# A change to a kernel

A Trainium2 kernel in Tile. Each change is traced through the code before it is run; then its result is given, and at the end why.

## The inputs

From the reference program:

~~~python
D_MODEL = 1024
BATCH = 1
SEQ = 256
DEPTH = 1
D_FF = 2816
A_HEADS = 8
A_HEAD_DIM = 64
A_WIDTH = A_HEADS * A_HEAD_DIM
MOBA_BLOCK = 256
MOBA_TOPK = 3
Q_CHUNK = 64
G_GROUPS = 8
G_CHUNK = 128
G_WIDTH = 512
G_GROUP_DIM = G_WIDTH // G_GROUPS
IN_WIDTH = 3 * A_WIDTH + 2 * G_WIDTH
N_BRANCHES = 2
EPS = 1e-6
kernel_name = "hybrid_moba_gmlp_macaron_block"
_drawn_inputs = setup_inputs
def setup_inputs(seed: int = 0) -> dict:
    key = jax.random.key(seed)
    ks = jax.random.split(key, 24)
    L, D = DEPTH, D_MODEL
    def w(k, shape, fan_in, mult=1.0):
        return jax.random.normal(k, shape, jnp.float32) * (mult * fan_in ** -0.5)
    def gain(k, shape):
        return 1.0 + 0.05 * jax.random.normal(k, shape, jnp.float32)
    def bias(k, shape, s=0.02):
        return s * jax.random.normal(k, shape, jnp.float32)
    return {
        "x": jax.random.normal(ks[0], (BATCH, SEQ, D), jnp.float32),
        "ffn1_norm": gain(ks[1], (L, D)),
        "ffn1_w_gate": w(ks[2], (L, D, D_FF), D),
        "ffn1_w_up": w(ks[3], (L, D, D_FF), D),
        "ffn1_w_down": w(ks[4], (L, D_FF, D), D_FF),
        "mix_norm": gain(ks[5], (L, D)),
        "w_in": w(ks[6], (L, D, IN_WIDTH), D),
        "gmlp_ln_g": gain(ks[7], (L, G_WIDTH)),
        "gmlp_ln_b": bias(ks[8], (L, G_WIDTH)),
        "gmlp_w_s": w(ks[9], (L, G_GROUPS, G_CHUNK, G_CHUNK), G_CHUNK, 0.5),
        "gmlp_b_s": 1.0 + bias(ks[10], (L, G_GROUPS, G_CHUNK), 0.05),
        "w_branch_attn": w(ks[11], (L, A_WIDTH, D), A_WIDTH),
        "w_branch_gmlp": w(ks[12], (L, G_WIDTH, D), G_WIDTH),
        "w_gate": w(ks[13], (L, D, N_BRANCHES * D), D),
        "b_gate": bias(ks[14], (L, N_BRANCHES * D)),
        "w_out": w(ks[15], (L, D, D), D),
        "ffn2_norm": gain(ks[16], (L, D)),
        "ffn2_w_gate": w(ks[17], (L, D, D_FF), D),
        "ffn2_w_up": w(ks[18], (L, D, D_FF), D),
        "ffn2_w_down": w(ks[19], (L, D_FF, D), D_FF),
        "final_norm": gain(ks[20], (D,)),
    }
def setup_inputs(seed=0):
    import zlib
    import numpy as np
    out = dict(_drawn_inputs(seed))
    spreads = {}
    factors = {'gmlp_ln_g': 8.0,
     'gmlp_ln_b': 34.678,
     'gmlp_b_s': 3.592,
     'b_gate': 8.0,
     'ffn2_norm': 3.061}
    for name, (base, spread) in spreads.items():
        noise = np.random.default_rng([zlib.crc32(name.encode()), seed]).standard_normal(out[name].shape)
        drawn = base * np.exp(spread * noise) if base else spread * noise
        out[name] = __import__('jax').numpy.asarray(drawn.astype(out[name].dtype))
    for name, factor in factors.items():
        out[name] = (out[name] * factor).astype(out[name].dtype)
    return out
~~~

## The kernel

This version passes the check below.

~~~python
from contextlib import ExitStack
import numpy as np
import concourse.bass as bass
import concourse.tile as tile
from concourse import mybir
from concourse._compat import with_exitstack
from concourse.masks import make_identity
F32 = mybir.dt.float32
F32R = mybir.dt.float32r
BF16 = mybir.dt.bfloat16
AF = mybir.ActivationFunctionType
ALU = mybir.AluOpType
AX = mybir.AxisListType
PSUM = bass.MemoryType.PSUM
P = 128
D = 1024
S = 256
NT = S // P
DFF = 2816
KB = D // P
FB = DFF // P
HEADS = 8
HD = 64
AW = HEADS * HD
GG = 8
GW = 512
EPS = 1e-6
UC = 256
CH = 256
NC = DFF // CH
FIRST = 2
RING = 5
RAW = 7
DEEP = RING - 1
ALONE = RING - 2
PAIRED = RING - 3
SEVEN = (0, 2, 4, 6)
REST = [k for k in range(FB) if k // 2 not in SEVEN]
PLAIN = len(REST) // 2
WARM = 17
@with_exitstack
def block_kernel(ctx, tc, t, out):
    nc = tc.nc
    consts = ctx.enter_context(tc.tile_pool(name="consts", bufs=1))
    rawp = ctx.enter_context(tc.tile_pool(name="rawp", bufs=RAW))
    sump = ctx.enter_context(tc.tile_pool(name="sump", bufs=2))
    wp = ctx.enter_context(tc.tile_pool(name="wp", bufs=RING))
    act = ctx.enter_context(tc.tile_pool(name="act", bufs=1))
    tmp = ctx.enter_context(tc.tile_pool(name="tmp", bufs=2))
    small = ctx.enter_context(tc.tile_pool(name="small", bufs=4))
    psum = ctx.enter_context(tc.tile_pool(name="psum", bufs=8, space=PSUM))
    dram = ctx.enter_context(tc.tile_pool(name="dram", bufs=1, space=bass.MemoryType.DRAM))
    def bank(name):
        return psum.tile([P, 512], F32, tag="ps", name=name)
    def by_32(x):
        return x.rearrange("p (q t) -> p q t", t=32)
    def h_block(c):
        return h[:, c // 4, :, c % 4 * 32:(c % 4 + 1) * 32]
    ROW = S + 2 * CH
    front = act.tile([P, 2 * FB * S], F32, tag="aT", name="front")
    def load_front(queue, k, end, c0=0, c1=ROW):
        a, b = KB * (k + c0 > 0) + k * ROW + c0, KB + (end - 1) * ROW + c1
        queue.dma_start(front[:, a:b], t["first"][:, a:b])
    load_front(nc.sync, 0, 1, 0, S + CH)
    load_front(nc.scalar, 0, 1, S + CH, ROW)
    load_front(nc.sync, 1, 2)
    ident = consts.tile([P, P], F32, name="ident")
    make_identity(nc, ident)
    nhalf = consts.tile([P, 1], F32, name="nhalf")
    nc.vector.memset(nhalf, -0.5)
    eps = consts.tile([P, 1], F32, name="eps")
    nc.vector.memset(eps, EPS)
    ones = consts.tile([P, P], F32R, name="ones")
    nc.scalar.activation(ones, ident, AF.Identity, scale=0.0, bias=1.0)
    warm = small.tile([P, 1], F32, tag="warm", name="warm", bufs=1)
    nc.scalar.activation(warm, nhalf, AF.Silu)
    zeros = act.tile([P, S], BF16, tag="ws", name="zeros")
    nc.vector.memset(zeros, 0.0)
    wps = bank("warm")
    for i in range(WARM):
        nc.tensor.matmul(wps[:, :S], zeros[:, :P], zeros, start=True, stop=True)
    units = []
    def add_units(name, n):
        first = len(units)
        units.extend((name, i) for i in range(n))
        return first
    f1 = add_units("f1", 2 * NC)
    f1d = []
    for n in range(PLAIN):
        if n < len(SEVEN):
            f1d.append((len(units), n))
            units.extend([("f1s", n, "single"), ("f1s", n, "sums")])
        f1d.append((len(units), None))
        units.append(("f1d", n))
    mq, mk, mgv = (len(units) + i for i in range(3))
    units.extend((name, i) for i in range(2) for name in ("q", "k", "gv"))
    mu, mv = (add_units(name, 2) for name in ("u", "v"))
    mg = add_units("gate", 8)
    mb = len(units)
    units.extend([("bg", 0), ("ba", 0), ("bg", 1), ("ba", 1)])
    mo = add_units("out", 4)
    f2 = add_units("f2", 2 * NC)
    f2d = []
    for i in range(FB // 2):
        f2d.append(len(units))
        units.extend([("f2d", i, "single"), ("f2d", i, "sums")] if i in SEVEN else [("f2d", i)])
    def kind(i):
        return units[i][2] if len(units[i]) > 2 else None
    parts, raws = {}, {}
    fetched, done_to = [2 * FIRST], [2 * FIRST]
    hold = [None]
    def unit_tile(i):
        a, b = t[units[i][0]].shape[2:]
        shape = {"single": [P, 3, 2, 512], "sums": [P, 4, 2, 512]}.get(kind(i), [P, a, 2, b])
        parts[i] = wp.tile(shape, F32R, tag="w", name=f"w{i}")
    def half(i, hf):
        a = t[units[i][0]].shape[2]
        return slice(hf * a // 2, (hf + 1) * a // 2)
    def fetch_to(n):
        while fetched[0] < min(n, hold[0] or n, 2 * len(units)):
            i, hf = divmod(fetched[0], 2)
            fetched[0] += 1
            if kind(i) == "sums":
                continue
            name, u = units[i][:2]
            _, p, a, b = t[name].shape
            raws[i, hf] = rawp.tile([P, a // 2, b], F32, tag="raw", name=f"raw{i}_{hf}")
            nc.sync.dma_start(raws[i, hf], t[name][u][:, half(i, hf), :])
    def split_half(later=False):
        i, hf = divmod(done_to[0], 2)
        if hf == 0:
            unit_tile(i)
        fetch_to(done_to[0] + RAW)
        done_to[0] += 1
        if kind(i):
            return quarters(i, hf)
        w, sl = parts[i], half(i, hf)
        return split(w[:, sl, 0, :], w[:, sl, 1, :], raws.pop((i, hf)), later)
    def quarters(i, hf):
        w = parts[i]
        if kind(i) == "single":
            r = raws[i, hf].rearrange("p one (n c) -> p (one n) c", c=512)
            r, to = (r, w[:, 1:3]) if hf else (r[:, :1], w[:, :1])
        else:
            if hf == 0:
                (a, b), (c, d) = ([r[:, 0, n:n + 512] for n in (0, 512)] for r in [raws.pop((i - 1, k)) for k in range(2)])
                for k in range(2):
                    raws[i, k] = sump.tile([P, 2, 512], F32, tag="sum", name=f"sum{i}_{k}")
                first, second = raws[i, 0], raws[i, 1]
                nc.vector.tensor_add(first[:, 0], a, b)
                nc.vector.tensor_add(first[:, 1], b, d)
                nc.vector.tensor_add(second[:, 0], first[:, 0], d)
                nc.vector.tensor_add(second[:, 1], second[:, 0], c)
            r, to = raws.pop((i, hf)), w[:, 2 * hf:2 * hf + 2]
        return split(to[:, :, 0, :], to[:, :, 1, :], r)
    def split_to(n):
        while done_to[0] < 2 * min(n, len(units)):
            split_half()
        fetch_to(done_to[0] + RAW)
    def unit(i, ahead=PAIRED):
        split_to(i + 1 + ahead)
        return parts[i]
    def mm_high(ps, st, both, first, last):
        nc.tensor.matmul(ps, st, both.rearrange("p two n -> p (two n)"), start=first, stop=last)
    def mm_low(ps, st, both):
        n = both.shape[-1]
        nc.tensor.matmul(ps[:, n:], st, both[:, 0, :], start=False, stop=False)
    def by_passes(sides, ks=range(KB), K=KB):
        for k in ks:
            if k < K - 1:
                for ps, of in sides:
                    (sh, _), both = of(k)
                    mm_high(ps, sh, both, k == 0, False)
        for k in ks:
            for ps, of in sides:
                (_, sl), both = of(k)
                mm_low(ps, sl, both)
        if K - 1 in ks:
            for ps, of in sides:
                (sh, _), both = of(K - 1)
                mm_high(ps, sh, both, False, True)
    def mm3(ps, st, mv_, first, last):
        (sh, sl), (mh, ml) = st, mv_
        nc.tensor.matmul(ps, sh, mh, start=first, stop=False)
        nc.tensor.matmul(ps, sh, ml, start=False, stop=False)
        nc.tensor.matmul(ps, sl, mh, start=False, stop=last)
    def split(hi, lo, src, later=False):
        nc.scalar.copy(hi, src)
        def rest():
            nc.vector.tensor_sub(lo, src, hi.bitcast(F32))
        return rest if later else rest()
    def alloc_T(name, tags):
        return [act.tile([P, 4, 2, S], F32R, tag=tag, name=f"{name}{c}") for c, tag in enumerate(tags)]
    def both_of(nT, k):
        return nT[k // 4][:, k % 4]
    def block_of(nT, k):
        return both_of(nT, k)[:, 0, :], both_of(nT, k)[:, 1, :]
    def in_order():
        return tc.manual_schedule(engines={mybir.EngineType.DVE, mybir.EngineType.Activation})
    squares = {}
    def square(two, pair, name, tag=None):
        if pair == 0:
            squares[name] = act.tile([P, KB, S], F32, tag=tag, name=f"sq{name}")
        to = squares[name][:, 2 * pair:2 * pair + 2, :]
        if len(two.shape) == 4:
            to = to.rearrange("p b (q t) -> p b q t", t=32)
        nc.scalar.activation(to, two, AF.Square, scale=D ** -0.5)
    def token_sums(name, engine=nc.vector):
        sq = squares[name]
        for n in (4, 2, 1):
            engine.tensor_add(sq[:, :n, :], sq[:, :n, :], sq[:, n:2 * n, :])
    def sum_parts(name):
        sq = squares[name]
        squares[name] = tmp.tile([P, 2, S], F32R, tag="hg", name=f"sqp{name}")
        split(squares[name][:, 0, :], squares[name][:, 1, :], sq[:, 0, :])
    def token_factors(name):
        ps = bank(f"sums{name}")
        nc.tensor.matmul(ps, ones, squares.pop(name).rearrange("p two n -> p (two n)"), start=True, stop=True)
        ms = small.tile([P, NT], F32, tag="ms", name=f"ms{name}")
        for j in range(NT):
            so_far = EPS
            for q in range(2):
                own = tmp.tile([P, P], BF16, tag="own", name=f"own{name}{j}{q}", bufs=1)
                to = ms[:, j:j + 1] if q else small.tile([P, 1], F32, tag="ms1", name=f"ms1{name}{j}")
                nc.vector.tensor_tensor_reduce(own, ps[:, q * S + j * P:q * S + (j + 1) * P], ident, 1.0, so_far,
                                               op0=ALU.mult, op1=ALU.add, accum_out=to)
                so_far = to
        r = small.tile([P, NT], F32, tag="rstd", name=f"rstd{name}")
        nc.gpsimd.tensor_tensor(r, ms, nhalf.to_broadcast([P, NT]), op=ALU.pow)
        return [r[:, j:j + 1] for j in range(NT)]
    HALVES = ((0, 512), (512, 512))
    def high_part(nT, c, gain):
        nc.scalar.activation(by_32(block_of(nT, c)[0]), h_block(c), AF.Identity, scale=gain[:, c:c + 1])
    def low_part(nT, c, gain):
        hi, low = block_of(nT, c)
        nc.vector.scalar_tensor_tensor(by_32(low), h_block(c), gain[:, c:c + 1], by_32(hi).bitcast(F32),
                                       op0=ALU.mult, op1=ALU.subtract)
    def down_features(i0, n_units, both_of_k, scale, gain, nT, name, free, near, behind):
        acc = [bank(f"acc{name}{c}") for c in range(KB)]
        K = 2 * n_units
        def blocks(cs, ks):
            def of(c):
                def at(k):
                    w, sl = parts[i0 + k // 2], slice(c * P, (c + 1) * P)
                    return (w[:, k % 2, 0, sl], w[:, k % 2, 1, sl]), both_of_k(k)
                return at
            by_passes([(acc[c], of(c)) for c in cs], ks, K)
        far = n_units - near
        for i in range(far):
            unit(i0 + i, ALONE if i == far - 1 else PAIRED)
            for cs in ((range(4), range(4, 6), range(6, KB)) if i == 0 else (range(KB),)):
                blocks(cs, (2 * i, 2 * i + 1))
            for then in behind[i:i + 1]:
                then()
        lows = []
        for c in range(KB):
            blocks([c], range(2 * far, K))
            for q in range(2):
                nc.vector.scalar_tensor_tensor(h_block(c), by_32(acc[c][:, q * S:(q + 1) * S]), scale, h_block(c),
                                               op0=ALU.mult, op1=ALU.add)
            high_part(nT, c, gain)
            if c:
                low_part(nT, c - 1, gain)
            if c in (4, KB - 1):
                lows.append(split_half(True))
            if c % 2:
                pair = h[:, c // 4, :, (c - 1) % 4 * 32:(c % 4 + 1) * 32]
                square(pair.rearrange("p q (b t) -> p b q t", t=32), c // 2, name, free)
        low_part(nT, KB - 1, gain)
        for rest in lows:
            rest()
        token_sums(name)
        sum_parts(name)
    def product(banks, name, key, st, w, last):
        first = key not in banks
        if first:
            banks[key] = bank(f"acc{name}" + "_".join(map(str, key)))
        mm3(banks[key], st, w, first, last)
    def seven(name, at, i, tokens_of, acc, shared, ahead=DEEP):
        a, b, d = tokens_of(2 * i, 0), tokens_of(2 * i + 1, 0), tokens_of(2 * i + 1, 1)
        last = i == SEVEN[-1]
        def of(w, n):
            return w[:, n, 0, :], w[:, n, 1, :]
        def form(n):
            return tuple(hidden.forms[i][:, n, two, :] for two in range(2))
        w = unit(at, ahead)
        product(shared, name, (1,), a, of(w, 0), last)
        product(acc, name, (0, 0), b, of(w, 1), False)
        product(acc, name, (0, 512), form(3), of(w, 2), False)
        w = unit(at + 1, ahead)
        product(shared, name, (5,), form(0), of(w, 0), last)
        product(shared, name, (7,), form(1), of(w, 1), last)
        product(shared, name, (6,), form(2), of(w, 2), last)
        product(acc, name, (1, 0), d, of(w, 3), False)
    def settle_seven(name, shared, scale, hh):
        p1, p5, p6, p7 = (shared[n,] for n in (1, 5, 6, 7))
        both = sump.tile([P, 2, 512], F32, tag="sum", name=f"both{name}")
        m, u = both[:, 0], both[:, 1]
        def add(x, by, j, c0):
            to = hh[:, j, c0:c0 + 512]
            nc.vector.scalar_tensor_tensor(to, x, by, to, op0=ALU.mult, op1=ALU.add)
        nc.scalar.copy(u, p1)
        add(p1, scale, 0, 0)
        nc.vector.tensor_add(u, p6, u)
        nc.vector.tensor_add(m, p7, u)
        add(m, scale, 1, 0)
        def rest():
            nc.vector.tensor_add(u, p5, u)
            add(u, -scale, 0, 512)
            nc.vector.tensor_add(m, p5, m)
            add(m, -scale, 1, 512)
        return rest
    def down(at, part_of, scale, hh, name, done, cuts, behind):
        acc, shared = {}, {}
        K = 2 * len(at)
        near = K - 4
        def add(ps, j, c0, n):
            sl = slice(c0, c0 + n)
            nc.vector.scalar_tensor_tensor(hh[:, j, sl], ps, scale, hh[:, j, sl], op0=ALU.mult, op1=ALU.add)
        def tokens_of(k, j):
            return tuple(p[:, j * P:(j + 1) * P] for p in part_of(k))
        def ends(j, c0, k):
            return k == (K - 1 if (c0, 512) in cuts[j] else near - 1)
        for i in range(len(at) - 2):
            if i in SEVEN:
                seven(name, at[i], i, tokens_of, acc, shared)
                if i == SEVEN[-1]:
                    settle_seven(name, shared, scale, hh)()
            else:
                w = unit(at[i], DEEP)
                for kk in range(2):
                    for j in range(NT):
                        for c0, n in HALVES:
                            product(acc, name, (j, c0), tokens_of(2 * i + kk, j),
                                    tuple(w[:, kk, two, c0:c0 + n] for two in range(2)), ends(j, c0, 2 * i + kk))
            for then in behind[i:i + 1]:
                then()
        for j in range(NT):
            for c0, n in HALVES:
                if (c0, n) not in cuts[j]:
                    add(acc[j, c0], j, c0, n)
        for j in range(NT):
            for hf, (c0, n) in enumerate(cuts[j]):
                whole = (c0, n) in HALVES
                ps = acc[j, c0] if whole else bank(f"end{name}{j}{c0}")[:, :n]
                for i in range(len(at) - 2, len(at)):
                    for kk in range(2):
                        k = 2 * i + kk
                        w = unit(at[i])
                        mm3(ps, tokens_of(k, j), tuple(w[:, kk, two, c0:c0 + n] for two in range(2)),
                            not whole and k == near, k == K - 1)
                add(ps, j, c0, n)
                done(hh, j, hf)
    def chunk(i0, nT, name, c, us=range(2), ps=None, apart=1, ahead=ALONE):
        if ps is None:
            ps = [bank(f"{name}_{c}{j}") for j in range(NT)]
        for u in us:
            w = unit(i0 + 2 * c + apart * u, ahead)
            for k in range(4):
                for j in range(NT):
                    st = tuple(p[:, j * P:(j + 1) * P] for p in block_of(nT, 4 * u + k))
                    mm3(ps[j], st, (w[:, k, 0, :], w[:, k, 1, :]), u + k == 0, u == 1 and k == 3)
        return ps
    def from_way(to, way):
        squares32 = way.rearrange("(q r) a n -> r q a n", r=32)
        for a in range(4):
            nc.sync.dma_start(to[32 * a:32 * a + 32], squares32[:, :, a, :])
    def by_token(way):
        return way.rearrange("(j p) a n -> p j (a n)", p=P)
    def settle_in(to, back):
        to = to.rearrange("p k two (q c) -> p two q k c", c=32)
        split(to[:, 0], to[:, 1], back.rearrange("p q (k c) -> p q k c", c=32))
    class Hidden:
        def __init__(self, name):
            self.name = name
            self.aT = act.tile([P, FB, 2, S], F32R, tag="aT", name=f"{name}h")
            self.turned, self.way, self.back, self.forms = {}, {}, {}, {}
        def glu(self, c, ps, rs):
            self.turned[c] = tmp.tile([P, NT, CH], F32, tag="hg", name=f"{self.name}t{c}")
            for j in range(NT):
                sg = tmp.tile([P, CH], F32, tag="s", name=f"{self.name}s{c}{j}")
                nc.scalar.activation(sg, ps[j][:, :CH], AF.Silu, scale=rs[j])
                a = tmp.tile([P, CH], F32, tag="a", name=f"{self.name}a{c}{j}")
                nc.vector.scalar_tensor_tensor(a, ps[j][:, CH:], rs[j], sg, op0=ALU.mult, op1=ALU.mult)
                nc.vector.transpose(self.turned[c][:, j, :], a)
        def blocks(self, p):
            return min(4, FB - 4 * p)
        def leave(self, c):
            p, e = divmod(c, 2)
            n = 32 * self.blocks(p)
            if e == 0:
                self.way[p] = dram.tile([S, 4, n], F32, name=f"{self.name}way{p}")
            nc.sync.dma_start(by_token(self.way[p])[:, :, CH * e:CH * (e + 1)], self.turned.pop(c))
        def arrive(self, p):
            n = 32 * self.blocks(p)
            beside = dict(tag="back", bufs=1) if n == P else dict(tag="hg")
            self.back[p] = tmp.tile([P, S // 32, n], F32, name=f"{self.name}back{p}", **beside)
            from_way(self.back[p], self.way.pop(p))
        def form_behind(self, c, tags):
            p, odd = divmod(c - 4, 2)
            for i in SEVEN if p >= 0 and not odd else ():
                if i // 2 == p:
                    n = SEVEN.index(i)
                    if n % 2 == 0:
                        self.two = act.tile([P, 2, 4, 2, P], F32R, tag=tags[n // 2], name=f"{self.name}forms{n}")
                    self.form(p, i % 2, self.two[:, n % 2])
        def form(self, p, e, to):
            def of(j, k):
                return self.back[p][:, 4 * j:4 * j + 4, 64 * e + 32 * k:64 * e + 32 * (k + 1)]
            f = tmp.tile([P, 4, P], F32, tag="form", name=f"{self.name}form{p}{e}", bufs=1)
            of_f = [f[:, n].rearrange("p (q c) -> p q c", c=32) for n in range(4)]
            nc.vector.tensor_sub(of_f[0], of(1, 1), of(1, 0))
            nc.vector.tensor_sub(of_f[1], of(0, 0), of(1, 0))
            nc.vector.scalar_tensor_tensor(of_f[2], of_f[0], -1.0, of(0, 0), op0=ALU.mult, op1=ALU.subtract)
            nc.vector.tensor_add(of_f[3], of_f[2], of(0, 1))
            split(to[:, :, 0, :], to[:, :, 1, :], f)
            self.forms[2 * p + e] = to
        def settle(self, p):
            settle_in(self.aT[:, 4 * p:4 * p + self.blocks(p)], self.back.pop(p))
        def move(self, c):
            if c:
                self.leave(c - 1)
            if c > 2:
                (self.arrive if c % 2 else self.settle)((c - 3) // 2)
        def rest(self):
            last = NC // 2
            def first():
                self.leave(NC - 1)
                self.arrive(last - 1)
                self.arrive(last)
            return [first, lambda: self.settle(last - 1), lambda: self.settle(last)]
    nT = alloc_T("n1", ("nA", "nB"))
    def inputs_of(rows):
        return rows.rearrange("p (k c) -> p k c", k=KB)[:, :, :S]
    for i in range(FIRST):
        unit_tile(i)
    for k in range(KB):
        if k > 1:
            load_front(nc.sync, k, k + 1)
        row = front[:, KB + k * ROW:KB + (k + 1) * ROW]
        x, w, g = row[:, :S], row[:, S:], front[:, k:k + 1]
        x_hi, x_lo = block_of(nT, k)
        hi, lo = (parts[k // 4][:, k % 4, q, :] for q in range(2))
        def x_high():
            nc.scalar.activation(x_hi, x, AF.Identity, scale=g)
        def x_low():
            nc.vector.scalar_tensor_tensor(x_lo, x, g, x_hi.bitcast(F32), op0=ALU.mult, op1=ALU.subtract)
        with in_order():
            x_high()
            if k == 0:
                nc.vector.tensor_copy(hi[:, :CH], w[:, :CH])
                nc.scalar.copy(hi[:, CH:], w[:, CH:])
            else:
                nc.scalar.copy(hi, w)
            x_low()
            for c in (slice(0, CH), slice(CH, 2 * CH)) if k == 0 else (slice(0, 2 * CH),):
                nc.vector.tensor_sub(lo[:, c], w[:, c], hi[:, c].bitcast(F32))
    fetch_to(2 * FIRST + 6)
    sums = [[bank(f"f1_0{j}") for j in range(NT)]]
    for k in range(KB):
        hi, lo = (parts[k // 4][:, k % 4, q, :] for q in range(2))
        st = [tuple(p[:, j * P:(j + 1) * P] for p in block_of(nT, k)) for j in range(NT)]
        for c in (slice(0, CH), slice(CH, 2 * CH)) if k == 0 else (slice(0, 2 * CH),):
            for j in range(NT):
                nc.tensor.matmul(sums[0][j][:, c], st[j][0], hi[:, c], start=k + c.start == 0, stop=False)
        for j in range(NT):
            nc.tensor.matmul(sums[0][j], st[j][1], hi, start=False, stop=False)
        for j in range(NT):
            nc.tensor.matmul(sums[0][j], st[j][0], lo, start=False, stop=k == KB - 1)
    with in_order():
        x = inputs_of(front[:, KB:KB + KB * ROW])
        split_to(f1 + 3)
        for pair in range(KB // 2):
            square(x[:, 2 * pair:2 * pair + 2, :], pair, "1", "nC")
        split_half()
        token_sums("1")
        split_half()
        sum_parts("1")
        sums.append(chunk(f1, nT, "f1", 1))
        rs = token_factors("1")
        sums.append(chunk(f1, nT, "f1", 2))
        hidden = Hidden("f1")
        for c in range(2):
            hidden.glu(c, sums[c], rs)
    ht1 = act.tile([P, NT, D], F32, tag="nD", name="ht1")
    for j in range(NT):
        nc.sync.dma_start(ht1[:, j, :], t["by_tokens"][j * P:(j + 1) * P, :])
    for c in range(2, NC):
        if c > 2:
            sums.append(chunk(f1, nT, "f1", c, ahead=DEEP))
            hidden.form_behind(c, ("h", "nC"))
            for moved in (1, 2, 3) if c == 3 else (c,):
                hidden.move(moved)
        hidden.glu(c, sums[c], rs)
    cols = consts.tile([P, 2 * KB + GG], F32, name="cols")
    nc.sync.dma_start(cols, t["cols"])
    gain2, gain3, bs = cols[:, :KB], cols[:, KB:2 * KB], cols[:, 2 * KB:]
    wsT = act.tile([P, GG, P], F32, tag="ws", name="wsT")
    nc.sync.dma_start(wsT, t["w_sT"])
    nc.gpsimd.affine_select(out=wsT, in_=wsT, compare_op=ALU.is_ge, fill=0.0, base=0,
                            pattern=[[0, GG], [1, P]], channel_multiplier=-1)
    mask = consts.tile([P, P], F32, name="mask")
    nc.gpsimd.memset(mask, 0.0)
    nc.gpsimd.affine_select(out=mask, in_=mask, compare_op=ALU.is_ge, fill=-3.0e38,
                            base=0, pattern=[[-1, P]], channel_multiplier=1)
    nT2 = alloc_T("n2", ("nA", "nB"))
    h = act.tile([P, 2, S // 32, P], F32, tag="h", name="h")
    with in_order():
        h_way = [dram.tile([S, 4, P], F32, name=f"hway{f}") for f in range(2)]
        means = {}
        def add(f, j, ps):
            x = ht1[:, j, f * 512:(f + 1) * 512]
            nc.vector.scalar_tensor_tensor(x, ps, 0.5, x, op0=ALU.mult, op1=ALU.add)
            turned_h = tmp.tile([P, NT, CH], F32, tag="hg", name=f"turnedh{f}{j}").rearrange("p a n -> p (a n)")
            nc.vector.transpose(turned_h, x)
            nc.sync.dma_start(by_token(h_way[f])[:, j], turned_h)
            ss = small.tile([P, 1], F32, tag="ss", name=f"ss2{f}{j}")
            sq = tmp.tile([P, 512], BF16, tag="sq", name=f"sq2{f}{j}", bufs=1)
            nc.scalar.activation(sq, x, AF.Square, scale=D ** -0.5, accum_out=ss)
            m = small.tile([P, 1], F32, tag="ms", name=f"ms2{f}{j}")
            nc.gpsimd.tensor_add(m, ss, means[j] if f else eps)
            means[j] = m
        def norm_parts(f):
            for c in range(4 * f, 4 * f + 4):
                high_part(nT2, c, gain2)
                low_part(nT2, c, gain2)
        rest = hidden.rest()
        acc, shared, settled = {}, {}, []
        def tokens_of(b, j):
            return tuple(p[:, j * P:(j + 1) * P] for p in (hidden.aT[:, b, 0, :], hidden.aT[:, b, 1, :]))
        for n, (at, s) in enumerate(f1d):
            ahead = 1 if len(SEVEN) * 2 - 2 <= n < len(SEVEN) * 2 else DEEP
            if s is not None:
                seven("down1", at, SEVEN[s], tokens_of, acc, shared, ahead)
                if s == len(SEVEN) - 1:
                    settled.append(settle_seven("down1", shared, 0.5, ht1))
            else:
                w = unit(at, ahead)
                slots = range(4 * units[at][1], 4 * units[at][1] + 4)
                ends = slots[-1] == 2 * len(REST) - 1
                for slot, j in [(x, j) for j in range(NT) for x in slots] if ends else [(x, j) for x in slots for j in range(NT)]:
                    f, b = divmod(slot, len(REST))
                    last = b == len(REST) - 1
                    product(acc, "down1", (j, f * 512), tokens_of(REST[b], j),
                            tuple(w[:, slot % 4, two, :] for two in range(2)), last)
                    if last:
                        add(f, j, acc[j, f * 512])
                        if j == NT - 1:
                            from_way(h[:, f], h_way[f])
                            if f == 0:
                                settled.pop()()
            for then in rest[n:n + 1]:
                then()
            if n == len(f1d) - 3:
                norm_parts(0)
        hold[0] = 2 * mg
        psq = chunk(mq, nT2, "q", 0, [0], apart=3)
        rs2 = []
        for j in range(NT):
            rs2.append(small.tile([P, 1], F32, tag=f"rstd2{j}", name=f"rstd2{j}", bufs=1))
            nc.gpsimd.tensor_tensor(rs2[j], means[j], nhalf, op=ALU.pow)
        psk = chunk(mk, nT2, "k", 0, [0], apart=3)
        norm_parts(1)
        psgv = chunk(mgv, nT2, "gv", 0, [0], apart=3)
        mixed = act.tile([P, 2 * FB, S], F32, tag="aT", name="mixed")
        mix_a, mix_b = mixed[:, :FB], mixed[:, FB:]
        def tokens(blocks):
            return blocks.rearrange("p (j a) t -> p j (a t)", j=NT)
        gates = tokens(mix_a[:, :2 * KB])
        gv, va, ut = tokens(mix_a[:, 16:20]), tokens(mix_b[:, 0:4]), tokens(mix_b[:, 4:8])
        lng, lnb = (mix[:, 20:22].rearrange("p a t -> p (a t)") for mix in (mix_a, mix_b))
        prob = [mix_b[:, 8:12, :].rearrange("p a (b n) -> p (a b) n", b=2), mix_b[:, 12:20, :]]
        gmT, = alloc_T("gm", ("nD",))
        gm_way, gm_turned = dram.tile([S, 4, P], F32, name="gmway"), (lng, lnb)
        on_way = [dram.tile([(j + 1) * P, 4, S], F32, name=f"on_way{j}") for j in range(NT)]
        turned, mix = [], []
        qk_way = [dram.tile([S, 4, P], F32, name=f"qkway{i}") for i in range(2)]
        qk_turned = [tokens(mix_b[:, b:b + 4]) for b in (8, 12)]
        def turn_qk(i, ps):
            by_tokens = tokens(mix_a[:, 8 + 4 * i:12 + 4 * i])
            for j in range(NT):
                nc.scalar.activation(by_tokens[:, j], ps[j], AF.Copy, scale=rs2[j])
                nc.vector.transpose(qk_turned[i][:, j], by_tokens[:, j])
        def scores(j):
            n = (j + 1) * P
            per = 512 // n
            pr2 = prob[j].rearrange("p (a two) n -> p a two n", two=2)
            for a0 in range(0, HEADS // 2, per):
                pair = [bank(f"sc{j}{a0}{two}") for two in range(2)]
                for a in range(per):
                    for two in range(2):
                        r = slice(two * HD, (two + 1) * HD)
                        c = slice((a0 + a) * 32, (a0 + a + 1) * 32)
                        nc.tensor.matmul(pair[two][:, a * n:(a + 1) * n], qT[r, a0 + a, j * P:(j + 1) * P],
                                         kT[r, :n // 32, c], start=True, stop=True)
                for two in range(2):
                    ps = pair[two].rearrange("p (a n) -> p a n", a=per)
                    to = pr2[:, a0:a0 + per, two, :]
                    if j:
                        nc.scalar.copy(to[:, :, :n - P], ps[:, :, :n - P])
                    nc.vector.tensor_add(to[:, :, n - P:], ps[:, :, n - P:],
                                         mask[:, None, :].to_broadcast([P, per, P]))
        def exponents(j):
            mx = small.tile([P, HEADS], F32, tag="mx", name=f"mx{j}")
            nc.vector.tensor_reduce(mx, prob[j], axis=AX.X, op=ALU.max)
            nm = small.tile([P, HEADS], F32, tag="nm", name=f"nm{j}")
            nc.vector.tensor_scalar(nm, mx, -(HD ** -0.5), None, op0=ALU.mult)
            sm = small.tile([P, HEADS], F32, tag="sm", name=f"sm{j}")
            for hd in range(HEADS):
                nc.scalar.activation(prob[j][:, hd, :], prob[j][:, hd, :], AF.Exp, bias=nm[:, hd:hd + 1],
                                     scale=HD ** -0.5, accum_out=sm[:, hd:hd + 1])
            return sm
        def probabilities(j, sm):
            n, pr = (j + 1) * P, prob[j]
            ri = small.tile([P, HEADS], F32, tag="ri", name=f"ri{j}")
            nc.vector.reciprocal(ri, sm)
            nc.vector.tensor_mul(pr, pr, ri[:, :, None].to_broadcast([P, HEADS, n]))
            turned.append(mix_a[:, 2 * KB:2 * KB + 4, :] if j == 0 else
                          act.tile([P, KB, S], F32, tag="nC", name="turned1"))
            nc.vector.transpose(turned[j].rearrange("p b (h c) -> p b h c", c=32),
                                pr.rearrange("p h (b c) -> p b h c", c=32))
        def to_keys(j):
            for b in range(4):
                nc.sync.dma_start(on_way[j][:, b, :].rearrange("(k r) n -> r k n", r=32),
                                  turned[j][32 * b:32 * (b + 1)])
        def by_keys(j):
            for t0 in range(j + 1):
                b0 = 8 + 4 * (j + t0)
                nc.sync.dma_start(mix_b[:, b0:b0 + 4, :], on_way[j][t0 * P:(t0 + 1) * P])
        def spatial():
            mix.extend(bank(f"mix{i}") for i in range(2))
            for g in range(GG):
                nc.tensor.matmul(mix[g // 4][:, g % 4 * P:(g % 4 + 1) * P], wsT[:, g, :],
                                 gv[:, :, g * HD:(g + 1) * HD], start=True, stop=True)
        def gated(j, i):
            c = slice(i * S, (i + 1) * S)
            m = tmp.tile([P, 4, HD], F32, tag="s", name=f"mixb{j}{i}")
            nc.vector.tensor_add(m, mix[i].rearrange("p (g j d) -> p j g d", g=4, j=NT)[:, j],
                                 bs[:, 4 * i:4 * i + 4, None].to_broadcast([P, 4, HD]))
            m2 = tmp.tile([P, S], F32, tag="a", name=f"gm{j}{i}")
            nc.vector.tensor_mul(m2, m.rearrange("p g d -> p (g d)"), ut[:, j, c])
            nc.vector.transpose(gm_turned[j][:, c], m2)
        def gate(g, ps):
            c = slice(g * 512, (g + 1) * 512)
            for j in reversed(range(NT)):
                nc.vector.scalar_tensor_tensor(gates[:, j, c], ps[j], rs2[j], gates[:, 0, c],
                                               op0=ALU.mult, op1=ALU.add)
                nc.scalar.activation(gates[:, j, c], gates[:, j, c], AF.Sigmoid)
        def attend(hp):
            po = bank(f"po{hp}")
            for a in range(2):
                hd = 2 * hp + a
                r, c = slice(a * HD, (a + 1) * HD), slice(hd * 32, (hd + 1) * 32)
                nc.tensor.matmul(po[r, :S], va[:, 0, hd * HD:(hd + 1) * HD], mix_b[:, 8:16, c],
                                 start=True, stop=False)
                nc.tensor.matmul(po[r, P:S], va[:, 1, hd * HD:(hd + 1) * HD], mix_b[:, 16:20, c],
                                 start=False, stop=True)
            split(aoT[:, hp, 0, :], aoT[:, hp, 1, :], po[:, :S])
        def layer_norm(j):
            st = small.tile([P, 6], F32, tag="st", name=f"st{j}")
            nc.vector.bn_stats(st, gv[:, j, :])
            mvr = small.tile([P, 2], F32, tag="mvr", name=f"mvr{j}")
            nc.vector.bn_aggr(mvr, st)
            ve = small.tile([P, 1], F32, tag="ve", name=f"ve{j}")
            nc.vector.tensor_scalar(ve, mvr[:, 1:2], EPS, None, op0=ALU.add)
            r = small.tile([P, 1], F32, tag="lnr", name=f"lnr{j}")
            nc.gpsimd.tensor_tensor(r, ve, nhalf, op=ALU.pow)
            nc.vector.scalar_tensor_tensor(gv[:, j, :], gv[:, j, :], mvr[:, 0:1], lng, op0=ALU.subtract, op1=ALU.mult)
            nc.vector.scalar_tensor_tensor(gv[:, j, :], gv[:, j, :], r, lnb, op0=ALU.mult, op1=ALU.add)
        chunk(mq, nT2, "q", 0, [1], psq, 3)
        turn_qk(0, psq)
        chunk(mk, nT2, "k", 0, [1], psk, 3)
        nc.sync.dma_start(by_token(qk_way[0]), qk_turned[0])
        turn_qk(1, psk)
        nc.sync.dma_start(by_token(qk_way[1]), qk_turned[1])
        q_back = tmp.tile([P, S // 32, P], F32, tag="back", name="qback", bufs=1)
        from_way(q_back, qk_way[0])
        qk = act.tile([P, 2, 4 * S], F32, tag="nC", name="qk")
        kT = qk[:, 1].rearrange("p (q c) -> p q c", q=S // 32)
        from_way(kT, qk_way[1])
        nc.sync.dma_start(lng, t["ln_g"].to_broadcast([P, GW]))
        nc.sync.dma_start(lnb, t["ln_b"].to_broadcast([P, GW]))
        hold[0] = None
        fetch_to(done_to[0] + RAW)
        chunk(mgv, nT2, "gv", 0, [1], psgv, 3)
        for j in range(NT):
            nc.scalar.activation(gv[:, j, :], psgv[j], AF.Gelu_apprx_tanh, scale=rs2[j])
        qT = qk[:, 0].rearrange("p (k t) -> p k t", k=4)
        nc.scalar.copy(qT.rearrange("p k (q c) -> p q k c", c=32), q_back.rearrange("p q (k c) -> p q k c", c=32))
        for j in range(NT):
            layer_norm(j)
        psu = chunk(mu, nT2, "u", 0, [0])
        chunk(mu, nT2, "u", 0, [1], psu)
        for j in range(NT):
            nc.scalar.activation(ut[:, j, :], psu[j], AF.Gelu_apprx_tanh, scale=rs2[j])
        scores(0)
        scores(1)
        spatial()
        psv = chunk(mv, nT2, "v", 0, [0])
        nc.sync.dma_start(gates[:, 0, :], t["b_gate"].to_broadcast([P, 2 * D]))
        sums = [exponents(j) for j in range(NT)]
        for j in range(NT):
            gated(j, 0)
        probabilities(0, sums[0])
        to_keys(0)
        chunk(mv, nT2, "v", 0, [1], psv)
        probabilities(1, sums[1])
        for j in range(NT):
            gated(j, 1)
            nc.scalar.activation(va[:, j, :], psv[j], AF.Copy, scale=rs2[j])
        to_keys(1)
        by_keys(0)
        for j in range(NT):
            nc.sync.dma_start(by_token(gm_way)[:, j], gm_turned[j])
        gate(0, chunk(mg, nT2, "g", 0))
        psg = chunk(mg, nT2, "g", 1, [0])
        by_keys(1)
        gm_back = tmp.tile([P, S // 32, P], F32, tag="back", name="gmback", bufs=1)
        from_way(gm_back, gm_way)
        gate(1, chunk(mg, nT2, "g", 1, [1], psg))
        gate(2, chunk(mg, nT2, "g", 2))
        settle_in(gmT, gm_back)
        gate(3, chunk(mg, nT2, "g", 3))
        m_way = [dram.tile([S, 4, UC // 4], F32, name=f"mway{p}") for p in range(4)]
        m_turned = {}
        m_back = [mix_b[:, b:b + 2].rearrange("p a (q n) -> p (a q) n", n=UC // 4) for b in (8, 10, 12, 14)]
        def branch(ps, w, of, j, c):
            for k in range(4):
                st = tuple(p[:, j * P:(j + 1) * P] for p in block_of([of], k))
                mm3(ps, st, tuple(w[:, k, two, c] for two in range(2)), k == 0, k == 3)
        def settle(p):
            for b in range(2):
                k = 2 * p + b
                settle_in(mT[k // 4][:, k % 4:k % 4 + 1], m_back[p][:, :, b * 32:(b + 1) * 32])
        def merge(hf):
            w = unit(mb + 2 * hf, ALONE)
            for j in range(NT):
                ps = bank(f"pg{hf}{j}")
                branch(ps, w, gmT, j, slice(512))
                m = gates[:, j, D + 512 * hf:D + 512 * (hf + 1)]
                nc.vector.tensor_mul(m, ps, m)
                if hf:
                    settle(j)
            w = unit(mb + 2 * hf + 1, PAIRED if hf else ALONE)
            for p in (2 * hf, 2 * hf + 1):
                m_turned[p] = tmp.tile([P, NT, UC], F32, tag="hg", name=f"mt{p}")
                for j in range(NT):
                    ps = bank(f"pa{p}{j}")[:, :UC]
                    branch(ps, w, aoT, j, slice((p % 2) * UC, (p % 2 + 1) * UC))
                    m = gates[:, j, p * UC:(p + 1) * UC]
                    nc.vector.tensor_mul(m, ps, m)
                    nc.vector.tensor_add(m, m, gates[:, j, D + p * UC:D + (p + 1) * UC])
                    nc.vector.transpose(m_turned[p][:, j], m)
                nc.sync.dma_start(by_token(m_way[p]), m_turned[p])
            for p in (2 * hf, 2 * hf + 1):
                from_way(m_back[p], m_way[p])
        aoT, = alloc_T("ao", ("nC",))
        for hp in range(4):
            attend(hp)
        merge(0)
        mT = alloc_T("mg", ("nA", "nB"))
        merge(1)
        nT3 = alloc_T("n3", ("nC", "nD"))
        down_features(mo, 4, lambda k: both_of(mT, k), 1.0, gain3, nT3, "3", "aT", 1,
                      [lambda: settle(2), lambda: settle(3)])
        hidden = Hidden("f2")
        sums = [chunk(f2, nT3, "f2", 0), chunk(f2, nT3, "f2", 1, [0])]
        rs = token_factors("3")
        chunk(f2, nT3, "f2", 1, [1], sums[1])
        squares32 = act.tile([P, KB, KB, 32], F32, tag="nB", name="squares32")
        for c in range(2):
            hidden.glu(c, sums[c], rs)
            for b in range(4 * c, 4 * c + 4):
                nc.vector.transpose(squares32[:, b].rearrange("p (f c) r -> p f c r", f=2),
                                    h[:, :, b, :].rearrange("p f (c r) -> p f c r", r=32))
    hd = dram.tile([S, D], F32, name="hd")
    ht = act.tile([P, NT, D], F32, tag="nA", name="ht")
    for c in range(2, NC):
        ps = chunk(f2, nT3, "f2", c, ahead=DEEP)
        if c == 2:
            hidden.move(1)
        hidden.form_behind(c, ("h", "nB"))
        hidden.move(c)
        hidden.glu(c, ps, rs)
        if c == 3:
            for a in range(4):
                nc.sync.dma_start(hd[:, a * UC:(a + 1) * UC].rearrange("(b c) n -> c b n", c=32),
                                  squares32[32 * a:32 * a + 32].rearrange("p b k r -> p b (k r)"))
        elif c == 5:
            for j in range(NT):
                nc.sync.dma_start(ht[:, j, :], hd[j * P:(j + 1) * P, :])
        elif c == 7:
            gain4 = act.tile([P, D], F32, tag="ws", name="gain4")
            nc.sync.dma_start(gain4, t["final_norm"].to_broadcast([P, D]))
    last_cuts = (HALVES, ((0, 512), (512, 256), (768, 256)))
    ms, o = {}, {}
    def done3(new, j, i):
        c0, n = last_cuts[j][i]
        sl = slice(c0, c0 + n)
        if i == 0:
            o[j] = act.tile([P, 2 * D], F32, tag=f"n{'CD'[j]}", name=f"o{j}")
        last = c0 + n == D
        ss = small.tile([P, 1], F32, tag="ss", name=f"ss4{j}{i}")
        sq = tmp.tile([P, 512], BF16, tag="sq", name=f"sq4{j}{i}", bufs=1)
        if last:
            nc.vector.tensor_tensor_reduce(sq[:, :n], new[:, j, sl], new[:, j, sl], 1.0 / D, ms[j],
                                           op0=ALU.mult, op1=ALU.add, accum_out=ss)
        else:
            nc.scalar.activation(sq[:, :n], new[:, j, sl], AF.Square, scale=D ** -0.5, accum_out=ss)
        nc.vector.tensor_mul(o[j][:, sl], new[:, j, sl], gain4[:, sl])
        if not last:
            m = small.tile([P, 1], F32, tag="ms", name=f"ms4{j}{i}")
            nc.gpsimd.tensor_add(m, ss, ms[j] if i else eps)
            ms[j] = m
            return
        r = small.tile([P, 1], F32, tag="rstd", name=f"rstd4{j}")
        nc.gpsimd.tensor_tensor(r, ss, nhalf, op=ALU.pow)
        y, rows = o[j][:, :D], slice(j * P, (j + 1) * P)
        if j == 0:
            nc.scalar.activation(y[:, :512], y[:, :512], AF.Copy, scale=r)
            nc.gpsimd.tensor_mul(y[:, 512:], y[:, 512:], r.to_broadcast([P, 512]))
            nc.sync.dma_start(out[rows, :512], y[:, :512])
            nc.sync.dma_start(out[rows, 512:], y[:, 512:])
        else:
            nc.scalar.activation(y[:, :384], y[:, :384], AF.Copy, scale=r)
            nc.scalar.dma_start(out[rows, :384], y[:, :384])
            for a, b in ((384, 704), (704, D)):
                nc.vector.tensor_scalar(y[:, a:b], y[:, a:b], r, None, op0=ALU.mult)
                nc.sync.dma_start(out[rows, a:b], y[:, a:b])
    down(f2d, lambda k: (hidden.aT[:, k, 0, :], hidden.aT[:, k, 1, :]), 0.5, ht, "h3", done3, last_cuts,
         hidden.rest())
def _packed(inputs):
    def cols(w, k, c):
        kk, n = w.shape
        return w.reshape(kk // P, P, n // c, c).transpose(2, 1, 0, 3)
    def by_half(w):
        return w.reshape(2, KB // 2, P, -1).transpose(0, 2, 1, 3)
    def rows(w):
        kk, n = w.shape
        return w.reshape(kk // (2 * P), 2, P, n).transpose(0, 2, 1, 3)
    def columns(g, n):
        return g.reshape(n, P).T
    a = {k: np.asarray(v) for k, v in inputs.items()}
    order = np.arange(D).reshape(4, KB, P // 4).transpose(1, 0, 2).reshape(-1)
    x = a["x"][0][:, order]
    w_in = a["w_in"][0][order]
    pairs = {n: np.stack([a[f"ffn{n}_w_{of}"][0][order].reshape(D, NC, CH) for of in ("gate", "up")], 2)
             for n in (1, 2)}
    by_k = np.concatenate([x.reshape(S, KB, P).transpose(2, 1, 0),
                           pairs[1][:, 0].reshape(KB, P, 2 * CH).transpose(1, 0, 2)], 2)
    hidden = np.concatenate([p * 512 + np.arange(32 * 4 * n).reshape(4, n, 32).transpose(1, 0, 2).reshape(-1)
                             for p in range(-(-FB // 4)) for n in [min(4, FB - 4 * p)]])
    four = np.arange(512).reshape(4, 4, P // 4).transpose(1, 0, 2).reshape(-1)
    merged = np.concatenate([p * UC + np.arange(UC).reshape(4, 2, P // 4).transpose(1, 0, 2).reshape(-1)
                             for p in range(4)])
    def chunks(w):
        return w.reshape(2, 4, P, -1, 512).transpose(3, 0, 2, 1, 4).reshape(-1, P, 4, 512)
    turned = np.arange(D).reshape(4, 2, 4, P // 4).transpose(1, 0, 2, 3).reshape(-1)
    down1 = a["ffn1_w_down"][0][hidden][:, turned]
    first = np.concatenate([columns(a["ffn1_norm"][0][order], KB), by_k.reshape(P, -1)], 1)
    got = {
        "first": first,
        "f1": chunks(pairs[1]), "f2": chunks(pairs[2]),
        "by_tokens": a["x"][0][:, turned],
        "f1s": rows(down1)[list(SEVEN)],
        "f1d": down1.reshape(FB, P, 2, 512)[REST].transpose(2, 0, 1, 3).reshape(PLAIN, 4, P, 512).transpose(0, 2, 1, 3),
        "f2d": rows(a["ffn2_w_down"][0][hidden]),
        "q": by_half(w_in[:, :AW][:, four]), "k": by_half(w_in[:, AW:2 * AW][:, four]),
        "v": by_half(w_in[:, 2 * AW:3 * AW]),
        "u": by_half(w_in[:, 3 * AW:3 * AW + GW]), "gv": by_half(w_in[:, 3 * AW + GW:]),
        "gate": chunks(a["w_gate"][0][order]),
        "ba": cols(a["w_branch_attn"][0], AW, 512), "bg": cols(a["w_branch_gmlp"][0][four], GW, 512),
        "out": rows(a["w_out"][0][merged][:, order]),
        "cols": np.concatenate([columns(a["mix_norm"][0][order], KB), columns(a["ffn2_norm"][0][order], KB),
                                a["gmlp_b_s"][0].T], 1),
        "b_gate": a["b_gate"],
        "final_norm": a["final_norm"][None],
        "ln_g": a["gmlp_ln_g"], "ln_b": a["gmlp_ln_b"],
        "w_sT": a["gmlp_w_s"][0].transpose(2, 0, 1),
    }
    return {k: np.ascontiguousarray(v) for k, v in got.items()}
def kernel(**inputs):
    import concourse.bacc as bacc
    from concourse.bass_utils import run_bass_kernel_spmd
    nc = bacc.Bacc("TRN2", target_bir_lowering=False, num_devices=1, dynamic_dma_scratch_size=1024)
    arrays, t = {}, {}
    for name, a in _packed(inputs).items():
        arrays[f"in_{name}"] = a
        t[name] = nc.dram_tensor(f"in_{name}", a.shape, mybir.dt.from_np(a.dtype), kind="ExternalInput").ap()
    out = nc.dram_tensor("out_dram", (S, D), F32, kind="ExternalOutput").ap()
    with tile.TileContext(nc) as tc:
        with tc.manual_schedule(engines={mybir.EngineType.PE, mybir.EngineType.SP}):
            block_kernel(tc, t, out)
    r = run_bass_kernel_spmd(nc, [arrays], core_ids=[0])
    return r.results[0]["out_dram"].reshape(1, S, D)
~~~

## The check

Each version is built for the chip and then run in the instruction-level simulator with its race detector on. The run must end, and the outputs must be finite and agree with the reference within bounds. A version can fail by a data race, a semaphore race, a deadlock, NaN or inf, wrong values, a read of memory that it has not written, or a refusal by the build. The simulator fills memory that was never written with NaN and refuses most reads of bytes that still belong to an earlier tile. Tile gives a tile its slot at its first write; tiles of one tag take their slots in the order in which the code first writes them, while other ready work may be reordered; a deadlock over slots is found when the kernel is built.

## Change 1, to the kernel above

~~~diff
--- before.py
+++ after.py
@@ -180,10 +180,34 @@
                 (sh, _), both = of(K - 1)
                 mm_high(ps, sh, both, False, True)
     def mm3(ps, st, mv_, first, last):
+        wrote.clear()
         (sh, sl), (mh, ml) = st, mv_
         nc.tensor.matmul(ps, sh, mh, start=first, stop=False)
         nc.tensor.matmul(ps, sh, ml, start=False, stop=False)
         nc.tensor.matmul(ps, sl, mh, start=False, stop=last)
+    wrote = {}
+    def half_product(ps, st, mv_, lower, first, last):
+        rows = slice(P // 2, P) if lower else slice(P // 2)
+        (sh, sl), (mh, ml) = st, mv_
+        for i, (s, m) in enumerate(((sh, mh), (sh, ml), (sl, mh))):
+            yield nc.tensor.matmul(ps, s[rows], m[rows], start=first and i == 0, stop=last and i == 2)
+    def after(ins, other, reason):
+        tc.add_manual_dep(ins.ins, other.ins.name,
+                          mybir.DependencyInfo(mybir.DependencyClass.Sync, mybir.DependencyReason.DATA), reason=reason)
+    def step(x, y):
+        (kx, *x), (ky, *y) = x, y
+        was = [at for key, lower in ((kx, False), (ky, True)) for by, at in [wrote.get(key, (lower, None))] if by != lower]
+        for n, (one, other) in enumerate(zip(half_product(*x[:3], False, *x[3:]), half_product(*y[:3], True, *y[3:]))):
+            if n == 0:
+                for done in was:
+                    after(one, done, "the other half is through")
+        done = nc.gpsimd.nop()
+        after(done, other, "half a product is through")
+        wrote[kx], wrote[ky] = (False, done), (True, done)
+    def quad(jobs):
+        a, b, c, d = jobs
+        for n, two in enumerate(((a, b), (c, d), (b, a), (d, c))):
+            step(*((*job[:4], job[4] and n < 2, job[5] and n > 1) for job in two))
     def split(hi, lo, src, later=False):
         nc.scalar.copy(hi, src)
         def rest():
@@ -329,10 +353,15 @@
             else:
                 w = unit(at[i], DEEP)
                 for kk in range(2):
-                    for j in range(NT):
-                        for c0, n in HALVES:
-                            product(acc, name, (j, c0), tokens_of(2 * i + kk, j),
-                                    tuple(w[:, kk, two, c0:c0 + n] for two in range(2)), ends(j, c0, 2 * i + kk))
+                    k = 2 * i + kk
+                    jobs = []
+                    for j, c0 in ((0, 0), (1, 512), (0, 512), (1, 0)):
+                        first = (j, c0) not in acc
+                        if first:
+                            acc[j, c0] = bank(f"acc{name}{j}{c0}")
+                        jobs.append(((name, j, c0), acc[j, c0], tokens_of(k, j),
+                                     tuple(w[:, kk, two, c0:c0 + 512] for two in range(2)), first, ends(j, c0, k)))
+                    quad(jobs)
             for then in behind[i:i + 1]:
                 then()
         for j in range(NT):
~~~

### Trace

1. The diff, hunk by hunk.
- Hunk 1a: `mm3` gains `wrote.clear()`; `wrote = {}` is defined after it.
- Hunk 1b: `half_product` issues three matmuls on partitions 0-63 or 64-127 of both F32R SBUF operands into a whole `[128, 512]` PSUM bank. `after` adds a Sync edge. `step` interleaves an upper and a lower half product and adds a `nc.gpsimd.nop()`. `quad` runs four steps.
- Hunk 2: in `down` (called once, name "h3"), the plain units replace four `product` calls per `kk` by one `quad` on the banks `acc[j, c0]`, tag "ps".

2. Which trips reach the new code? `f2d` has FB // 2 = 11 entries, so K = 22, near = 18, and `range(len(at) - 2)` gives i = 0..8. SEVEN takes 0, 2, 4, 6. The plain units are i = 1, 3, 5, 7, 8, that is k = 2, 3, 6, 7, 10, 11, 14, 15, 16, 17: ten quads. `wrote` is bound when `block_kernel` passes its definition, before the first `mm3` call in `chunk`, so the name resolves.

3. Banks and flags. At i = 0 `seven` creates `acc[0, 0]`, `acc[0, 512]` and `acc[1, 0]` through `product`. At k = 2 only `acc[1, 512]` is new, so `first` is true for job b alone. The live banks are four `acc` and four `shared`, 8 of `bufs=8`, the count the old loop had. In `quad`, `job[4] and n < 2` gives b its start at n = 0, as the lower half, matmul i = 0. That is the first write to that bank; the upper half at n = 2 has start false and adds. One start per bank, placed first.

4. Stop flags. `ends(j, c0, k)` is k == 21 when `(c0, 512) in cuts[j]`, else k == 17. Only (1, 512) is absent from `last_cuts[1]`, so b stops at k = 17. `job[5] and n > 1` puts the stop at n = 2, upper half, i = 2. Step n = 3 touches d and c only, so this is the last write to that bank before `add(acc[j, c0], j, c0, n)`.

5. Values. With a = (0,0), b = (1,512), c = (0,512), d = (1,0): n = 0 gives a upper, b lower; n = 1 c upper, d lower; n = 2 b upper, a lower; n = 3 d upper, c lower. Each bank gets both halves once, each with hi·hi, hi·lo, lo·hi. The contraction over 128 partitions is the sum of both halves. `s[rows]` is `[64, 128]`, `m[rows]` is `[64, 512]`, both starting at partition 0 or 64. `hidden.aT` is written by `settle` and `w` by `split_half` on all 128 partitions, at the same points as before. The arithmetic is unchanged apart from summation order.

6. Legality. The Trainium skill, "TensorE: Matmul & The Clock Gate", states that the row tile follows the start partition of the operands, at 0/32/64/96, and that row tiles run concurrently. Starts 0 and 64 comply. It also states that matmuls start and end in program order, which gives no separation in time. On a `nop` on GpSimd under Tile, the skill does not say whether the build accepts it; it has no PSUM operand.

7. The hazard. The Trainium skill, "PSUM — Partial Sum Buffer", states that different row tiles may not access one bank at the same time and that software must synchronise them. Within a step the two halves write different banks: a/b, c/d, b/a, d/c. The question is each bank's change from one half to the other.

8. What the generators issue. `zip` draws alternately: one0, other0, one1, other1, one2, other2 in PE order. The loop body runs after each pair is emitted, and at n == 0 adds `after(one, done, ...)` on one0 only. other0 follows one0 in the PE queue, so a wait that holds one0 holds other0. `done` waits for other2, the last matmul of its step, and matmuls end in order, so `done` covers all six.

9. First quad, k = 2. `seven` at i = 0 called `mm3`, so `wrote` is empty.
- n = 0: default `(lower, None)` fails `by != lower`; no waits. Then a: (False, D0), b: (True, D0).
- n = 1: no waits; c: (False, D1), d: (True, D1).
- n = 2: b wants False, holds True; a wants True, holds False; `was` = [D0, D0]. one0 waits for D0.
- n = 3: d and c likewise wait for D1.
Each change of half is behind `after(one, done, ...)`.

10. Second quad, k = 3, `wrote` kept: b (False, D2), a (True, D2), d (False, D3), c (True, D3). n = 0 wants a upper and b lower: both differ, wait D2. n = 1 wants c upper, d lower: wait D3. n = 2 and n = 3 repeat step 9. From i = 7 to i = 8 only `unit` runs (`behind` has three entries), so `wrote` survives and k = 16 waits on the nops of k = 15. No crossing inside a run of quads lacks an edge.

11. Borders with full matmuls. After k = 3, `seven` at i = 2 writes `shared (1,)` with three 128-row matmuls, then `acc (0,0)`; after k = 17, `mm3` writes `acc[0, 0]`, last touched by the lower half at n = 2. Before a quad, the last `mm3` wrote `acc (1,0)`, which n = 1 writes as a lower half. Can a full matmul overlap a half into one bank? It uses all row groups, so it shares rows with either half and is not a disjoint row tile; the collision cited in step 7 was measured between row tiles of one tiling mode. Program order on TensorE then governs, and `wrote.clear()` drops only edges that such a matmul makes unneeded. This rests on the wording of that rule, so some risk remains.

12. Is the nop a completion signal? The PSUM page cited in step 7 warns that an increment on a trailing nop of the same engine fires early. Here the nop sits on GpSimd and has a Sync edge on `other`, so it waits for the semaphore of the matmul itself. Its own increment follows that wait. The warning does not apply.

13. Deadlock. Edges run from an earlier matmul to a nop, and from the nop to a later matmul; all point forward in code order. GpSimd neighbours: the earlier `pow` in `token_factors("3")` and the later `tensor_add`, `pow` and `tensor_mul` of `done3`. Those later ones depend on matmuls that follow the quads, so they cannot become ready before the nops are through. There are 40 nops, and a duplicated edge to the same `done` asks for the same value twice. Slots: `acc[1, 512]` is now first written second in the quad, still the only new "ps" tile at k = 2; it takes a slot freed by `glu` of chunk 10, which does not depend on `down`.

14. Removed code. The four `product` calls carried only Tile's data edges on `aT`, `w` and the banks, which the new matmuls get from their own operands. `settle_seven` reads only `shared` banks, which no quad writes.

15. Weighing. Flags, halves and operands reproduce the old sums, and no fault is certain on the printed lines. The riskiest new access is the lower half into `acc[0, 0]` at n = 2 after the upper half at n = 0. It is closed by `after(one, done, "the other half is through")` together with `after(done, other, ...)`. Possible but unshown: a bank conflict reported at the borders of step 11, then a refusal of the nop or its edge. The forecast is a pass.

Verdict before the run: it passes the check (chance of passing: 62 in 100).

### Result

The version failed with a data race.

~~~text
PsumBankConflict: PSUM bank conflict (core 0): PE WRITE(acch30_0_4012) and the earlier PE WRITE(acch30_0_4012) both use PSUM bank 0, partitions 0-31, and nothing orders them: the earlier instruction is PE instruction #2153 and engine PE is only synchronized with PE instructions through #2147. PSUM collision: two Tensor Engine matmuls from different row tiles (stationary operands at SBUF partitions 64 and 0, tiling mode 64x128) write the same PSUM bank quadrant (partitions 0-127 and 0-127) without ordering. The PE array runs different row tiles of one tiling mode concurrently; on trn2 this is NRT error 1004 (PSUM_COLLISION) at 4 or more fp32 columns per matmul and silently wrong sums at 1-2 columns.
Prior Instruction I-4112 :  PE Matmult out=[dt.float32@acch30_0_4012_set:[[512, 128], [1, 512]]] in=[dt.float32r@w87_3910_set+264192:[[4096, 64], [1, 512]], dt.float32r@f2h_3010_set+722688:[[11264, 64], [1, 128]]] start_tensor_calc=False stop_tensor_calc=False tile_size=(64, 128) tile_position=(64, 0)  update:S[PE_49]+=6
Current Instruction I-4177 :  PE Matmult out=[dt.float32@acch30_0_4012_set:[[512, 128], [1, 512]]] in=[dt.float32r@w90_4020_set:[[4096, 64], [1, 512]], dt.float32r@f2h_3010_set+3072:[[11264, 64], [1, 128]]] start_tensor_calc=False stop_tensor_calc=False tile_size=(64, 128) tile_position=(0, 0) 
~~~

## Trying a fix

The message pairs two halves in `acch30_0`, bank 0. The prior I-4112 reads `f2h` at 722688 = 64 * 11264 + 1792, so k = 3, low part, j = 0: the last lower-half matmul of step n = 2. The current I-4177 reads `f2h` at 3072 = 6 * 512: k = 6, high part, upper half, step n = 0. Between them `seven` at i = 2 called `mm3`, whose `wrote.clear()` emptied the record, so `was` was empty and no wait was placed. PE had synchronised only through #2147, six matmuls before #2153. A full matmul in between keeps queue order but is no semaphore wait on the earlier half. The record must outlive `mm3`; dropping the clear also covers the other banks and the border into k = 14.

~~~diff
--- before.py
+++ after.py
@@ -181,5 +181,4 @@
                 mm_high(ps, sh, both, False, True)
     def mm3(ps, st, mv_, first, last):
-        wrote.clear()
         (sh, sl), (mh, ml) = st, mv_
         nc.tensor.matmul(ps, sh, mh, start=first, stop=False)
~~~

At k = 6, `step` now finds the entries of k = 3 and makes its first matmul wait for their `nop`, whose edge covers I-4112; k = 10 and k = 14 gain the same waits. The four keys are used only in this `down`, so no stale entry reaches another tile. The edges point forward and add no slots. Full matmuls next to halves had already run in this bank unreported before I-4177. What remains is an unseen fault later in `down`. Chance of passing: 91 in 100.

The patched version passed the check.

The run confirms that keeping `wrote` across `mm3` closes the report and shows no second fault; the patched version was not run on a chip. The patch cures the fault. It gives up only freedom of overlap: steps n = 0 and n = 1 of k = 6, 10 and 14 now wait for nops of the quad before `seven`. Every other line of the change stays, and no other place needs mending.

## Why change 1 failed

The rule that decides the case is in the message and in the Trainium skill, "PSUM — Partial Sum Buffer": software must synchronise different row tiles on one bank. Between two TensorE accesses to one tile's bank, Tile itself adds nothing beyond queue order. The kernel before the change was safe here because its matmuls in `down` all used the full 128 rows. Whether a chip would collide across the 27 intervening matmuls was not run.

The trace in hindsight. Step 11 went wrong: "`wrote.clear()` drops only edges that such a matmul makes unneeded." It tested a half against a neighbouring full matmul, but never the pair half to half across `seven`. It took a full matmul in queue order for a fence behind an earlier row tile, although step 6 had noted that program order "gives no separation in time".

Steps 9 and 10 ran k = 2 and k = 3 and the border from i = 7 to i = 8, and no step ran k = 6. Doing so shows it: k = 3 ends with a and c as lower halves, b and d as upper; `mm3` empties `wrote`; k = 6 writes the opposite halves with `was` empty at n = 0 and n = 1. The same gap stands before k = 10 and k = 14.

Step 15's "no fault is certain" is therefore false for the check. It also named the wrong access as the riskiest: the one at n = 2 has its wait, while the upper half into `acc[0, 0]` at k = 6 has none after the lower half of k = 3. The doubt about the nop was unfounded: the version built, and the patched version passed with its nops.

To carry over. Where a table of last writers decides the waits between row tiles on a PSUM bank, follow every line that clears it and run the first trip after the clear. Full matmuls queued in between are not a semaphore wait on the earlier row tile, and the race detector did not accept them as ordering.
